# A change to a kernel

A Trainium2 kernel in raw Bass. Each change is traced through the code before it is run; then its result is given, and at the end why.

## The inputs

From the reference program:

~~~python
D_MODEL = 1024
BATCH = 1
SEQ = 256
DEPTH = 1
EPS = 1e-6
GRID_W = 64
D_MIX = D_MODEL
GLA_HEADS = 4
GLA_DK = 64
GLA_DV = 128
GLA_KEY_WIDTH = GLA_HEADS * GLA_DK
GLA_WIDTH = GLA_HEADS * GLA_DV
GLA_GATE_RANK = 16
GLA_GATE_NORM = 16.0
GLA_CHUNK = 64
ATT_HEADS = 8
ATT_KV_HEADS = 2
ATT_HEAD_DIM = 64
ATT_WIDTH = ATT_HEADS * ATT_HEAD_DIM
ATT_KV_WIDTH = ATT_KV_HEADS * ATT_HEAD_DIM
Q_BLOCK = 128
ROPE_THETA = 10000.0
N_GROUPS = 8
EXPERTS_PER_GROUP = 8
N_EXPERTS = N_GROUPS * EXPERTS_PER_GROUP
TOP_K = 2
D_EXPERT = 512
MOE_BLOCK = 128
IN_SIZES = (GLA_KEY_WIDTH, GLA_KEY_WIDTH, GLA_WIDTH, GLA_WIDTH,
            GLA_GATE_RANK, GLA_GATE_RANK,
            ATT_WIDTH, ATT_KV_WIDTH, ATT_KV_WIDTH)
D_IN = 2336
N_MEM = 256
NORM_EPS = 1e-6
NEG_INF = -1e30
MIX_WIDTH = D_MODEL
MOBA_WIDTH = MIX_WIDTH // 2
RET_WIDTH = MIX_WIDTH - MOBA_WIDTH
MOBA_HEAD_DIM = 64
MOBA_HEADS = MOBA_WIDTH // MOBA_HEAD_DIM
MOBA_BLOCK = 256
MOBA_TOPK = 3
MOBA_Q_BLOCK = 32
def setup_inputs(seed=0):
    out = dict(first_inputs(seed))
    for name, value in second_inputs(seed + 1).items():
        if name != "x":
            out[name + "_2"] = value
    return out
def setup_inputs(seed=0):
    import zlib
    import numpy as np
    out = dict(_drawn_inputs(seed))
    spreads = {}
    factors = {'gla_up_fwd_bias': 2.936,
     'gla_out_gain': 3.78,
     'q_norm_gain': 2.859,
     'k_norm_gain': 2.768,
     'b_group': 4.863,
     'b_expert': 5.897,
     'att_out_gain': 4.025,
     'norm2_gain': 2.816}
    for name, (base, spread) in spreads.items():
        noise = np.random.default_rng([zlib.crc32(name.encode()), seed]).standard_normal(out[name].shape)
        drawn = base * np.exp(spread * noise) if base else spread * noise
        out[name] = __import__('jax').numpy.asarray(drawn.astype(out[name].dtype))
    for name, factor in factors.items():
        out[name] = (out[name] * factor).astype(out[name].dtype)
    return out
~~~

## The kernel

This version passes the check below. Parts that the changes do not touch are left out, as marked.

~~~python
from contextlib import ExitStack
import numpy as np
import concourse.bass as bass
from concourse import mybir
F32 = mybir.dt.float32
I32 = mybir.dt.int32
ALU = mybir.AluOpType
ACT = mybir.ActivationFunctionType
AX = mybir.AxisListType
P = 128
SEQ, D = 256, 1024
TT = SEQ // P
# ... lines 13 to 16 left out
GQA_H, GQA_KV, HD = 8, 2, 64
# ... lines 18 to 27 left out
POST_RING = len(POST_SLOTS)
MOBA_H, RET_H, RET_DK, RET_DV = 8, 4, 64, 128
CROSS_H, CROSS_D = 4, 256
D_FF = 2816
KF = D_FF // P
# ... lines 33 to 39 stand in the diff
TOK = 32
BATCH = 4
NB = NE // BATCH
MAX_ROUNDS = SEQ // TOK
# ... lines 44 to 84 left out
    at, n = {}, 0
    for name, a in cols.items():
        at[name] = (n, n + a.shape[1])
# ... lines 88 to 111 left out
def build(nc, t_in, consts, out):
    c1_at, c2_at = consts["c1_at"], consts["c2_at"]
    with ExitStack() as ctx:
# ... lines 115 to 117 left out
        for signal, stages in (
                ("ss", "n1 mm att n2 fin pm om+pc oc+pf of"),
                ("rstd", "n1 mm gqa att n2 fin pm ret om+pc oc+pf of"),
                ("n", "mix mix2 pc pf"),
                ("tp", "n1 mm mix n2 pm mix2 pc pf"),
                ("Ta", "n1 mm mix n2 pm mix2 pc cmix pf"),
                ("Tv", "n1 mm mix n2 pm mix2 pc cmix pf")):
            base = 0
            for group in stages.split():
                names = group.split("+")
                for i, stage in enumerate(names):
                    counted[f"{stage}_{signal}"] = ("all_" + signal, base + i + 1 - len(names), len(names))
                base += (1 if group == "gqa" else TT) * len(names)
# ... lines 131 to 133 left out
        for signal, counts in (("mm", (10, 4, IN2_MM[6], 4, 9, 9)), ("ev0", (5, 2, IN2_EV[0][6], 2, 3, 3)),
                               ("ev1", (5, 2, IN2_EV[1][6], 2, 6, 6))):
            base = 0
            for stage, n in zip("in out in2 out2 cq co".split(), counts):
                if (stage, signal) != ("out", "ev0"):
                    counted[f"{stage}_{signal}"] = ("all_" + signal, base, 1)
                    base += n
        for signal in ("sc", "nm", "exp", "scaled", "ptp", "PT", "pv"):
            for stage, base in (("gqa", 0), ("moba", 8), ("cross", 14)):
# ... lines 143 to 149 stand in the diff
            counted[signal] = (name, base, 1)
        FIRST_QUARTERS = ("w1_first", "w1_second", "w1_third", "w1_in0")
        SUM_AT = {u: 4 * i for i, u in enumerate(IN2_SEVEN)}
        SUM_AT["cq"] = 4 * len(IN2_SEVEN)
        SUM_AT["co"] = SUM_AT["cq"] + 5
        counted["in2_T"], counted["down_T"] = ("down_T", 0, 1), ("down_T", SUM_AT["co"] + 5, 1)
        def in2_sum(u, part):
            return at("in2_T", SUM_AT[u] + 1 + ("t1", "t2", "b12", "t4", "rows").index(part))
        def cq_joined(part):
            return at("cq_ev1", 1 + ("u0", "P6", "P5", "P7", "P3", "P4").index(part))
        def co_joined(part):
            return at("co_ev1", 1 + ("P6", "P5", "P7", "P3", "u0", "P4").index(part))
# ... lines 162 to 170 left out
        def gs_at(stage, i):
            last = GU_SEVEN - 1
            if stage in ("p1", "silu11", "p7", "p5", "silu384"):
                return at("gs_act", 5 * i + 1 + ("p1", "silu11", "p7", "p5", "silu384").index(stage))
            if stage == "sums":
                return at("gs_dve", max(4 * i - 2, 1))
            return at("gs_dve", {"mult11": 4 * i + 3, "join": 4 * i + 4, "mult384": 4 * i + 5}[stage] - (i == last))
        for signal in ("moe_g", "moe_gu", "moe_d"):
            counted[signal] = (signal, 1, 1)
        def S(name):
            name = counted.get(name, (name,))[0]
            if name not in sems:
                sems[name] = ctx.enter_context(nc.semaphore(name))
            return sems[name]
        def at(name, value):
            _, base, stride = counted.get(name, (name, 0, 1))
            return S(name), base + stride * value
        ring = sb("ring", RING * SLOT)
        x = sb("x", TT * D).rearrange("p (t d) -> p t d", t=TT)
        xn = sb("xn", TT * D).rearrange("p (t d) -> p t d", t=TT)
# ... lines 191 to 194 left out
        big = sb("big", 6144)
        aux = sb("aux", 8192)
# ... lines 197 to 212 left out
        bank = [ctx.enter_context(nc.psum_tensor(f"bank{i}", [P, 512], F32)) for i in range(8)]
# ... lines 214 to 280 left out
        xn_flat = xn[:, :, :].rearrange("p t d -> p (t d)")
        c_kT = aux[:, 4096:6144].rearrange("p (k s) -> p k s", k=KD)
        c_v = aux[:, 0:2048].rearrange("p (t d) -> p t d", t=TT)
        mem = row_gain
        cv_weights = [aux[:, k * D:(k + 1) * D] for k in range(4)] + [xT_[:, 0:D], xT_[:, D:2 * D], mix_[:, 0:D], mix_[:, D:2 * D]]
        CV_COLS = CK_COLS = D // NB
        dead = c1_at["cum_f"][0]
        ck_weights = ([aux[:, 6144:7168], aux[:, 7168:8192], aux[:, 4096:5120], aux[:, 5120:6144], ck_rows[:, 0:D], ck_rows[:, D:2 * D],
                       row_gain[:, 0, :], c1[:, dead:dead + D]])
        moe_v = aux[:, 0:2 * D].rearrange("p (t d) -> p t d", t=TT)
        moe_k = aux[:, 6144:8192].rearrange("p (t d) -> p t d", t=TT)
# ... lines 292 to 294 left out
        mem_junk = aux[:, 1024:3072].rearrange("p (t d) -> p t d", t=TT)
# ... lines 296 to 300 left out
        in2_S = [aux[:, 2048 + 512 * m:2560 + 512 * m].rearrange("p (k s) -> p k s", k=4) for m in range(4)]
        in2_T = {1: [post_scratch[:, 1024 * m:1024 * (m + 1)] for m in range(3)]}
        in2_T[2] = in2_T[4] = [mix_[:, 0:1024], mix_[:, 1024:2048], c1[:, dead:dead + D]]
        in2_T[3] = in2_T[5] = [row_gain[:, 1, :], aux[:, 6144:7168], aux[:, 7168:8192]]
        in2_T["co"] = [big[:, 3072 + 1024 * m:3072 + 1024 * (m + 1)] for m in range(3)]
        in2_T["cq"] = [post_scratch[:, 1024 * m:1024 * (m + 1)] for m in range(1, 4)]
        SEVEN_UNIT = {"cq": 9, "co": 11}
# ... lines 308 to 316 left out
        probs2 = aux[:, 3072:3584].rearrange("p (i c) -> p i c", i=2)
        probsT2 = aux[:, 3584:4096].rearrange("p (i c) -> p i c", i=2)
        r_scores = post_scratch[:, 0:1536].rearrange("p (h c) -> p h c", h=RET_H)
        r_square = post_scratch[:, 2048:3072].rearrange("p (t c) -> p t c", t=TT)
        rope_tmp = xn_flat.rearrange("p (n t c) -> p n t c", n=4, t=TT)
        ret_o = xn_flat[:, 0:1024].rearrange("p (t c) -> p t c", t=TT)
        ret_g = xn_flat[:, 1024:2048].rearrange("p (t c) -> p t c", t=TT)
# ... lines 324 to 337 stand in the diff
        mem_rows = t_in["mem_2"][0].rearrange("(t p) d -> p t d", p=P)
        out_rows = out[0].rearrange("(t p) d -> p t d", p=P)
        def chunks(w):
            return w.rearrange("(k p) c -> p k c", p=P)
# ... lines 342 to 345 left out
        def cols_unit(w, c, signal, value):
            post.append((chunks(w)[:, :, c:c + 512], lambda s: s.rearrange("p (k c) -> p k c", k=KD), signal, value))
# ... lines 348 to 355 left out
        for u in range(N_GU):
            w = t_in["w_gate_up_2"][0]
            post.append(((chunks(w)[:, :, GU_COLS * u:GU_COLS * (u + 1)],
                          chunks(w)[:, :, D_FF + GU_COLS * u:D_FF + GU_COLS * (u + 1)]),
                         lambda s: s.rearrange("p (k w c) -> p k w c", k=KD, w=2),
                         *(("gu_mm", 2 * u + 2) if u < GU_FIRST else ("gs_mm", 7 * (u - GU_FIRST) + 7))))
        for n, kn in enumerate(DOWN_UNITS):
            post.append((chunks(t_in["w_down_2"][0])[:, 4 * n:4 * n + kn, :],
                         lambda s, m=kn: s[:, 0:m * D].rearrange("p (k c) -> p k c", k=m), "down_mm", n + 1))
        def in2_parts(u):
            w = post_slot(SEVEN_UNIT.get(u, u)).rearrange("p (j k n c) -> p j k n c", j=2, k=4, n=2)
            return ([w[:, j, :, n, :] for j in range(2) for n in range(2)],
                    [v.rearrange("p (k c) -> p k c", k=4) for v in in2_T[u]])
        def gate_up_parts(i):
            w = post_slot(12 + GU_FIRST + i).rearrange("p (j k w n c) -> p j k w n c", j=2, k=4, w=2, n=2)
            return ([w[:, j, :, :, n, :] for j in range(2) for n in range(2)],
                    [gs_T[i % 2][:, 1024 * m:1024 * (m + 1)].rearrange("p (k w c) -> p k w c", k=4, w=2) for m in range(3)])
        def gate_up_bank(i, m):
            return bank[(4 * (i + 1) + m) % 7][:, 0:SEQ]
        def gate_up_buffers(i):
            b = (xn_flat[:, 0:1536], aux[:, 6144:7680])[i % 2]
            return ([b[:, SEQ * m:SEQ * (m + 1)] for m in range(3)], b[:, 768:1536].rearrange("p (m w c) -> p m w c", m=3, w=2),
                    xn_flat[:, 1536 + P * (i % 2):1536 + P * (i % 2 + 1)])
        gs_T = [aux[:, 0:3072], aux[:, 3072:6144]]
        spare = c1[:, c1_at["cum_f"][0]:c1_at["cum_f"][0] + 1024]
        gs_S = [v.rearrange("p (k s) -> p k s", k=4) for v in (spare[:, 0:512], spare[:, 512:1024], row_gain[:, 1, 0:512], row_gain[:, 1, 512:1024])]
        gs_x = [[xT[:, 4 * j:4 * j + 4, t * P:(t + 1) * P] for j in range(2)] for t in range(TT)]
        def down_parts(n):
            h = DOWN_UNITS[n] // 2
            w = post_slot(G_DOWN + n)[:, 0:2 * h * D].rearrange("p (j k w c) -> p j k w c", j=2, k=h, w=2)
            sums = [down_T[n][:, 512 * h * i:512 * h * (i + 1)].rearrange("p (k c) -> p k c", k=h) for i in range(3)]
# ... lines 387 to 395 left out
        def post_wait(eng, u):
            eng.wait_ge(*at(f"w2_in{u % POST_RING}", 32 * (u // POST_RING + 1)))
        block = ctx.enter_context(nc.Block())
        @block.sync
        def _(sp):
            for t in range(TT):
                sp.dma_start(x[:, t, :], x_rows[:, t, :]).then_inc(S(f"x_in{t}"), 16)
            for g, (c, n) in enumerate(IN_UNITS):
                src = chunks(t_in["w_in"][0])[:, :, c:c + n]
                dst = slot(g)[:, 0:KD * n].rearrange("p (k c) -> p k c", k=KD)
                if g == 0:
                    for k, signal in enumerate(FIRST_QUARTERS):
                        sp.dma_start(dst[:, 2 * k:2 * k + 2, :], src[:, 2 * k:2 * k + 2, :]).then_inc(S(signal), 16)
# ... lines 409 to 431 left out
            def resident(dst, k, n, c, signal):
                sp.dma_start(dst.rearrange("p (k c) -> p k c", k=n), rows[:, k:k + n, c:c + D]).then_inc(S(signal), 16)
# ... lines 434 to 500 left out
        def _(pool):
# ... lines 502 to 517 left out
            def rstd(name, n, width, col, ready):
                pool.wait_ge(*at(f"{name}_ss", ready))
                pool.tensor_scalar(stat[:, col:col + n], stat[:, col:col + n], 1.0 / width, EPS, ALU.mult,
                                   ALU.add).then_inc(S("pool_chain"), 1)
# ... lines 522 to 580 left out
                rstd_tile("pf", t, 54)
            rstd_tile("of", 0, 56)
            pool.wait_ge(*at("last_ss", 2))
            pool.tensor_tensor(stat[:, 117:118], stat[:, 114:115], stat[:, 115:116], ALU.add).then_inc(S("pool_chain"), 1)
            pool.wait_ge(*at("pool_chain", pool_chain[0] + 1))
            pool.tensor_scalar(stat[:, 117:118], stat[:, 117:118], 1.0, EPS, ALU.mult, ALU.add).then_inc(S("pool_chain"), 1)
            pool.wait_ge(*at("pool_chain", pool_chain[0] + 2))
            pool.wait_ge(*at("last_ss", 3))
            pool.tensor_tensor(stat[:, 116:117], stat[:, 116:117], stat[:, 117:118], ALU.add).then_inc(S("pool_chain"), 1)
# ... lines 590 to 592 left out
        def _(pe):
            def transposes(name, src, t, b0=None):
                if b0 is None:
                    pe.wait_ge(*at(f"{name}_n", t + 1))
                    b0 = 4 + 2 * t
                for k in range(KD):
                    i = pe.transpose(bank[b0 + k // 4][:, (k % 4) * P:(k % 4 + 1) * P],
                                     src[:, t, k * P:(k + 1) * P], ident)
                i.then_inc(S(f"{name}_tp"), 1)
# ... lines 602 to 604 left out
            def wait_T(name, t):
                pe.wait_ge(*at(f"{name}_Ta", t + 1))
                pe.wait_ge(*at(f"{name}_Tv", t + 1))
# ... lines 608 to 965 left out
            with pe.Fori(0, rounds) as c, pe.Fori(0, NB) as b:
# ... lines 967 to 970 left out
                def hidden(part, q, dst, signal):
                    arrive(part, q)
                    w = slot(PRE_UNITS + MOE_UNITS.index((part, q))).rearrange("p (k c) -> p k c", k=KD)
                    for k in range(KD):
                        if (part, q, k) == ("gate", 0, 4):
                            pe.wait_ge(*at("moe_xg_v", it + 1))
                        for j in range(4):
                            i = pe.matmul(dst[TOK * j:TOK * (j + 1), 0:P], xg[:, k, TOK * q:TOK * (q + 1)],
                                          w[:, k, j * P:(j + 1) * P], start=(k == 0), stop=(k == KD - 1),
                                          tile_position=(0, TOK * j))
                    i.then_inc(S(signal), 1)
# ... lines 982 to 1041 left out
            def post_linear(name, T, lhsT, u, g):
                post_wait(pe, g)
                linear(name, T, lhsT, u, unit_of(g))
            def out_linear(name, T, g, next_T):
                for t in range(TT):
                    wait_T(T, t)
                    for u in range(2):
                        if t == 0:
                            post_wait(pe, g + u)
# ... lines 1051 to 1055 left out
            def in2_seven(u):
                (b11, b12, b21, b22), (t1, t2, t4) = in2_parts(u)
                s1, s2, s3, s4 = in2_S
                x00, x01, _, x11 = [gs_x[t][j] for t in range(TT) for j in range(2)]
                def block_product(b, left, right, first=True):
                    for k in range(4):
                        i = pe.matmul(in2_bank[u][b][:, 0:SEQ], left[:, k, :], right[:, k, :], start=(first and k == 0),
                                      stop=(k == 3), skip_group_check=not first)
                        if k == 3:
                            i.then_inc(S("in2_mm"), 1)
                        if k % 2 == 1:
                            yield
# ... lines 1068 to 1074 left out
                pe.wait_ge(*in2_sum(u, "t2"))
# ... lines 1076 to 1083 left out
                pe.wait_ge(*in2_sum(u, "b12"))
# ... lines 1085 to 1090 left out
                pe.wait_ge(*in2_sum(u, "t4"))
                yield from block_product(3, x11, t4, False)
            def in2_products():
                for u in range(6):
                    post_wait(pe, u)
# ... lines 1096 to 1228 left out
            post_wait(pe, 6)
# ... lines 1230 to 1242 left out
            post_wait(pe, 7)
# ... lines 1244 to 1255 left out
            def cq_products():
                (b11, b12, b21, b22), (t1, t2, t4) = in2_parts("cq")
                s1, s2, s3, s4 = in2_S
                x00, x01, _, x11 = [gs_x[t][j] for t in range(TT) for j in range(2)]
                def block_product(b, w, rows, first=True):
                    for m in range(2):
                        for k in range(4):
                            i = pe.matmul(bank[b][:, m * P:(m + 1) * P], w[:, k, m * P:(m + 1) * P], rows[:, k, :],
                                          start=(first and m == 0 and k == 0), stop=(k == 3), skip_group_check=True)
                    i.then_inc(S("cq_mm"), 1)
                wait_T("pc", 0)
                post_wait(pe, 8)
                linear_T("cq", 8, xT, 0, slice(0, P), None, out2_gone)
                post_wait(pe, 9)
                out2_gone(2)
                block_product(2, b11, x00)
                transposes("pc", xn, 1)
                pe.wait_ge(*at("cq_ev0", 1))
                block_product(2, b21, x01, False)
# ... lines 1275 to 1278 left out
                block_product(3, t2, s2)
                block_product(4, t1, s1)
                block_product(5, b12, s3)
                pe.wait_ge(*cq_joined("P5"))
                block_product(4, b22, s4, False)
                pe.wait_ge(*cq_joined("P7"))
                block_product(5, t4, x11, False)
            cq_products()
            pe.wait_ge(*at("ck_ev", 4))
# ... lines 1288 to 1294 stand in the diff
                        i = pe.matmul(bank[b][:, 0:SEQ], left[:, k, :], right[:, k, :], start=(first and k == 0),
                                      stop=(k == 3), skip_group_check=not first)
                    i.then_inc(S("co_mm"), 1)
                wait_T("cmix", 0)
                post_wait(pe, 11)
                block_product(3, x00, b11)
                post_wait(pe, 10)
                product("co", xT, 0, 0, unit_of(10))
                pe.wait_ge(*at("co_ev0", 1))
                block_product(3, x01, b21, False)
                wait_T("cmix", 1)
                pe.wait_ge(*in2_sum("co", "rows"))
                block_product(1, s2, t2)
                block_product(6, s1, t1)
                block_product(7, s3, b12)
                pe.wait_ge(*co_joined("P5"))
                block_product(6, s4, b22, False)
                product("co", xT, 0, 1, unit_of(10))
                transposes("pf", xn, 0)
                pe.wait_ge(*co_joined("P7"))
                block_product(7, x11, t4, False)
            co_products()
            def hidden(j, lo, hi):
                w = post_slot(12 + j // 2).rearrange("p (k w c) -> p k w c", k=KD, w=2)
                for gu in range(2):
                    for k in range(KD):
                        i = pe.matmul(bank[j % 4][:, gu * SEQ + lo:gu * SEQ + hi],
                                      w[:, k, gu, (j % 2) * P:(j % 2 + 1) * P],
# ... lines 1323 to 1345 stand in the diff
            def gate_up_products(i):
                (b11, b12, b21, b22), (t1, t2, t4) = gate_up_parts(i)
                s1, s2, s3, s4 = gs_S
                def block_product(m, left, right, first):
                    for k in range(4):
                        j = pe.matmul(gate_up_bank(i, m), left[:, k, :], right[:, k, :, :], start=(first and k == 0), stop=(k == 3),
                                      skip_group_check=not first)
                    j.then_inc(S("gs_mm"), 1)
                post_wait(pe, 12 + GU_FIRST + i)
# ... lines 1355 to 1375 stand in the diff
                w, (t1, t2, t4), (s1, s2, s3, s4), a = down_parts(n)
                left, right = {"P1": (a[0][0], w[:, 0, :, 0, :]), "P2": (a[0][1], w[:, 1, :, 0, :]), "P3": (s4, w[:, 1, :, 1, :]),
                               "P4": (a[1][1], t4), "P5": (s1, t1), "P6": (s2, t2), "P7": (s3, w[:, 0, :, 1, :])}[name]
                h = DOWN_UNITS[n] // 2
                for b, c in (P4_PARTS[lo:hi] if name == "P4" else [(DOWN_BANK[name], slice(0, 512))]):
# ... lines 1381 to 1384 left out
            for n in range(4):
                post_wait(pe, G_DOWN + n)
                pe.wait_ge(*at("ff_h", 4 * n + 4))
                pe.wait_ge(*at("down_T", n + 1))
                for name in DOWN_ORDER:
                    if (n, name) == (0, "P1"):
                        pe.wait_ge(*gs_at("join", GU_SEVEN - 2))
                    if (n, name) == (0, "P5"):
                        gate_up_turn(GU_SEVEN - 1)
                    if (n, name) == (0, "P4"):
                        pe.wait_ge(*at("ff_h", KF))
                    i = down_product(n, name)
                i.then_inc(S("down_mm"), 1)
            for n in (4, 5):
                post_wait(pe, G_DOWN + n)
                pe.wait_ge(*at("down_T", n + 1))
            for name in DOWN_ORDER[:-1]:
                down_product(4, name)
                down_product(5, name).then_inc(S("down_fin"), 1)
            for part in range(2):
                down_product(4, "P4", part, part + 1)
                down_product(5, "P4", part, part + 1).then_inc(S("down_fin"), 1)
        @block.scalar
        def _(act):
            A = nc.scalar.activation
            act_chain = [0]
            def link(i):
                i.then_inc(S("act_chain"), 1)
                act_chain[0] += 1
                act.wait_ge(*at("act_chain", act_chain[0]))
# ... lines 1415 to 1421 left out
            def evac_T(name, gain=None, dst=xT, tiles=range(TT), b0=(4, 6)):
                for t in tiles:
                    act.wait_ge(*at(f"{name}_tp", t + 1))
                    src = bank[b0[t]]
                    if gain is None:
                        i = A(dst[:, 0:4, t * P:(t + 1) * P], src[:, :].rearrange("p (k s) -> p k s", k=4), ACT.Copy)
                    else:
                        for k in range(4):
                            i = A(dst[:, k, t * P:(t + 1) * P], src[:, k * P:(k + 1) * P], ACT.Copy,
                                  scale=col_gain[:, gain, k:k + 1])
                    i.then_inc(S(f"{name}_Ta"), 1)
# ... lines 1433 to 1525 left out
            def silu_gate(t):
                act.wait_ge(*at(f"in_ev{t}", 5))
                A(gla_sg[:, t, :], proj[:, t, C_GG:C_GG + 512], ACT.Silu).then_inc(S("gg_silu"), 1)
# ... lines 1529 to 1557 left out
            with act.Fori(0, rounds) as c, act.Fori(0, NB) as b:
# ... lines 1559 to 1561 left out
                for q in range(BATCH):
# ... lines 1563 to 1571 left out
                    A(eg[:, q % 2, :], bank[q % 2][:, 0:P], ACT.Silu).then_inc(S("moe_e"), 1)
# ... lines 1573 to 1646 left out
            def gate(t):
                in2_ready(act, t, 5)
                A(ret_g[:, t, :], proj2[:, t, C_RG:C_RG + 512], ACT.Silu).then_inc(S("rg_silu"), 1)
# ... lines 1650 to 1665 left out
            def y_square(name, of, col, t):
                if name == "co":
                    act.wait_ge(*co_joined("P4" if t else "P3"))
                    act.wait_ge(*at("co_ev0", 3))
                else:
                    act.wait_ge(*at(f"{name}_ev{t}", 2))
                square(of, y, col, xn, t)
            def co_evac():
                act.wait_ge(*at("co_mm", 1))
                A(y[:, 0, 768:1024], bank[3][:, 0:SEQ], ACT.Copy)
                A(y[:, 1, 512:768], bank[3][:, 0:SEQ], ACT.Copy).then_inc(S("co_ev0"), 1)
                act.wait_ge(*at("co_mm", 2))
                A(y[:, 0, 0:512], bank[2][:, :], ACT.Copy).then_inc(S("co_ev0"), 1)
                act.wait_ge(*at("co_mm", 3))
                A(y[:, 0, 512:768], bank[3][:, 0:SEQ], ACT.Copy).then_inc(S("co_ev0"), 1)
            def y_and_next(name, of, col, nx, next_col, gain):
                if name == "co":
# ... lines 1683 to 1685 left out
                for t in range(TT):
                    y_square(name, of, col, t)
                    act.wait_ge(*at(f"{of}_x", t + 1))
                    square(nx, x, next_col, mix, t)
                    if (name, t) == ("out2", 1):
# ... lines 1691 to 1697 stand in the diff
                return c_qT[:, 4 + 2 * n:6 + 2 * n, t * P:(t + 1) * P]
            y_and_next("out2", "om", 48, "pc", 50, 3)
            act.wait_ge(*at("cq_mm", 2))
            A(cq_block(0, 0), bank_pair(2), ACT.Copy, scale=CROSS_D ** -0.5).then_inc(S("cq_ev0"), 1)
# ... lines 1702 to 1707 left out
            for n in range(TT * CROSS_H):
                act.wait_ge(*at("cross_nm", n + 1))
                if n >= 2:
                    act.wait_ge(*at("cross_ptp", n - 1))
                A(probs2[:, n % 2, :], bank[2 + n % 2][:, 0:SEQ], ACT.Exp, bias=negmax[:, n:n + 1],
                  accum_out=esum[:, n:n + 1]).then_inc(S("cross_exp"), 1)
                if n == 6:
# ... lines 1715 to 1723 stand in the diff
                A(quads[:, :, 0, :], quads[:, :, 0, :], ACT.Silu).then_inc(S("gs_act"), 1)
            def gate_up_turned(i):
# ... lines 1726 to 1738 stand in the diff
                A(e11, gate_up_bank(i, 0)[:, 0:P], ACT.Silu).then_inc(S("gs_act"), 1)
                act.wait_ge(*at("gs_mm", 7 * i + 4))
                A(p7, gate_up_bank(i, 2), ACT.Copy).then_inc(S("gs_act"), 1)
                if i >= 1:
                    gate_up_turned(i - 1)
                act.wait_ge(*at("gs_mm", 7 * i + 5))
# ... lines 1745 to 1747 left out
            act.wait_ge(*at("down_fin", 1))
            A(down_p1, DOWN_BANK["P1"][:, :], ACT.Copy).then_inc(S("down_p1"), 1)
            y_square("down", "of", 56, 0)
            for n, c in enumerate(LAST_PARTS):
                act.wait_ge(*at("down_ev1", n + 1))
                A(xn[:, 1, c], y[:, 1, c], ACT.Square, scale=D ** -0.5, accum_out=stat[:, 114 + n:115 + n]).then_inc(S("last_ss"), 1)
        @block.vector
        def _(dve):
            V = nc.vector
            dve_chain = [0]
            V.memset(xn[:, 0, 0:P], 0.0).then_inc(S("clock_in"), 1)
            def link(i):
                i.then_inc(S("dve_chain"), 1)
                dve_chain[0] += 1
                dve.wait_ge(*at("dve_chain", dve_chain[0]))
            def scaled(name, src, col, gain=None, dst=xn, signal=None, tiles=range(TT)):
                for t in tiles:
                    dve.wait_ge(*at(f"{name}_rstd", t + 1))
                    r = stat[:, col + t:col + t + 1]
                    if gain is None:
                        i = V.tensor_scalar(dst[:, t, :], src[:, t, :], r, None, ALU.mult)
                    else:
                        i = V.scalar_tensor_tensor(dst[:, t, :], src[:, t, :], r, gain, ALU.mult, ALU.mult)
                    i.then_inc(S(signal or f"{name}_n"), 1)
            def evac_T(name, gain=None, dst=xT, tiles=range(TT), b0=(4, 6)):
                for t in tiles:
                    dve.wait_ge(*at(f"{name}_tp", t + 1))
                    src = bank[b0[t] + 1]
                    if gain is None:
                        i = V.tensor_copy(dst[:, 4:8, t * P:(t + 1) * P], src[:, :].rearrange("p (k s) -> p k s", k=4))
                    else:
                        i = V.tensor_tensor(dst[:, 4:8, t * P:(t + 1) * P], src[:, :].rearrange("p (k s) -> p k s", k=4),
                                            col_gain[:, gain, 4:8].unsqueeze(2).to_broadcast([P, 4, P]), ALU.mult)
                    i.then_inc(S(f"{name}_Tv"), 1)
# ... lines 1782 to 1812 left out
            for a, b, g in ((0, GQA_H, 0), (GQA_H, NH, HD)):
                gain = qk_gain[:, g:g + HD].unsqueeze(1).unsqueeze(1).to_broadcast([P, TT, b - a, HD])
                i = V.tensor_tensor(qk[:, :, a:b, :], qk[:, :, a:b, :], gain, ALU.mult)
            link(i)
            for t in range(TT):
                dve.wait_ge(*at("gate_ln", t + 1))
                V.scalar_tensor_tensor(la[:, t, :], bank[6 + t][:, :], 0.0, gate_tmp[:, 0, t, :], ALU.min,
                                       ALU.subtract).then_inc(S("la"), 1)
# ... lines 1821 to 1889 left out
            def att_fold_squares(t):
# ... lines 1891 to 1893 left out
                V.tensor_tensor(q[:, 0, :], q[:, 0, :], q[:, 1, :], ALU.add).then_inc(S("att_folded"), 1)
# ... lines 1895 to 1901 left out
            def gla_squares_sum(t):
                dve.wait_ge(*at("gla_sq", 2 * (t + 1)))
                V.tensor_reduce(stat[:, 8 + 4 * t:12 + 4 * t], gate_tmp[:, 1, t, :].rearrange("p (h d) -> p h d", h=GLA_H),
                                AX.X, ALU.add).then_inc(S("gla_ss"), 1)
# ... lines 1906 to 2024 left out
            V.tensor_tensor(rg[0], lg, over(rs[0], NG), ALU.subtract).then_inc(S("route_d"), 1)
# ... lines 2026 to 2038 left out
            V.tensor_tensor(r8[2], r8[0], over(rs[1], EPG), ALU.subtract).then_inc(S("route_d"), 1)
# ... lines 2040 to 2060 left out
            with dve.Fori(0, rounds) as c:
                with dve.Fori(0, NB) as b:
# ... lines 2063 to 2093 left out
                    for n in range(4):
# ... lines 2095 to 2097 left out
                        V.tensor_tensor(xs, xs, bank[n][:, :], ALU.add).then_inc(S("moe_xadd"), 1)
                V.memset(first_round, 0.0)
                V.tensor_scalar(slots_now, slots_now, float(TOK), None, ALU.add).then_inc(S("moe_round"), 1)
# ... lines 2101 to 2114 left out
            evac_T("pm", 1)
            scaled("fin", x, 6, row_gain[:, 1, :], x, "x_final")
            def in2_sums(u, *parts):
                (b11, b12, b21, b22), (t1, t2, t4) = in2_parts(u)
                for part in parts:
                    if part == "t1":
                        post_wait(dve, SEVEN_UNIT.get(u, u))
                        V.tensor_tensor(t1, b12, b11, ALU.subtract).then_inc(S("in2_T"), 1)
                    elif part == "t2":
                        dve.wait_ge(*in2_sum(u, "t1"))
                        V.tensor_tensor(t2, b22, t1, ALU.subtract).then_inc(S("in2_T"), 1)
                    elif part == "b12":
                        V.tensor_tensor(b12, b22, b12, ALU.subtract).then_inc(S("in2_T"), 1)
                    else:
                        dve.wait_ge(*in2_sum(u, "t2"))
                        V.tensor_tensor(t4, b21, t2, ALU.subtract).then_inc(S("in2_T"), 1)
            def in2_seven(u, part):
                c, r = IN2_UNITS[u], [in2_scale[:, t:t + 1] for t in range(TT)]
                c12, c21, c22 = proj2[:, 0, c + SEQ:c + 2 * SEQ], proj2[:, 1, c:c + SEQ], proj2[:, 1, c + SEQ:c + 2 * SEQ]
                def joined(dst, b, s, a):
                    return V.scalar_tensor_tensor(dst, in2_bank[u][b][:, 0:SEQ], s, a, ALU.mult, ALU.add)
# ... lines 2136 to 2140 left out
                elif part == "P5":
# ... lines 2142 to 2144 left out
                elif part == "P7":
                    dve.wait_ge(*at("in2_mm", IN2_MM[u] + 5))
                    dve.wait_ge(*at("in2_ev1", IN2_EV[1][u] + 2))
                    joined(c22, 3, r[1], c22).then_inc(S("in2_ev1"), 1)
                elif part == "P3":
                    dve.wait_ge(*at("in2_mm", IN2_MM[u] + 6))
                    joined(c12, 2, r[0], c12).then_inc(S("in2_ev1"), 1)
# ... lines 2152 to 2162 stand in the diff
                return V.tensor_tensor(s4, gs_x[0][1], s2, ALU.subtract)
            row_sums("pm")
            in2_sums(1, "t1", "t2", "b12", "t4")
            def in2_evac(u):
# ... lines 2167 to 2172 left out
            def rope(c0, nh, hw, name, between=None):
# ... lines 2174 to 2183 left out
                link(V.tensor_tensor(lo, tmp[0], tmp[1], ALU.subtract))
                V.tensor_tensor(hi, tmp[2], tmp[3], ALU.add).then_inc(S("rope"), 1)
            def moba_max(n):
# ... lines 2187 to 2192 left out
                link(V.tensor_tensor(p, bank[2 + n % 2][:, :].rearrange("p (j s) -> p j s", s=w),
                                     C2("causal", 2 * P - w, 2 * P).unsqueeze(1).to_broadcast([P, len(heads), w]), ALU.add))
# ... lines 2195 to 2298 left out
            for t in range(TT):
                dve.wait_ge(*at("ret_sq", t + 1))
                V.tensor_reduce(stat[:, 40 + RET_H * t:40 + RET_H * (t + 1)],
                                r_square[:, t, :].rearrange("p (h d) -> p h d", h=RET_H), AX.X, ALU.add).then_inc(S("ret_ss"), 1)
# ... lines 2303 to 2318 left out
            def gained(ev, row, t):
                if ev == "co":
                    dve.wait_ge(*at("co_ev0", 3))
                    dve.wait_ge(*co_joined("P4" if t else "P3"))
# ... lines 2323 to 2326 left out
            def add_normed(of, col, signal, t, parts=1):
                dve.wait_ge(*at(f"{of}_rstd", t + 1))
                for n in range(parts):
                    c = slice(n * D // parts, (n + 1) * D // parts)
                    V.scalar_tensor_tensor(x[:, t, c], y_gained[:, c], stat[:, col + t:col + t + 1], x[:, t, c],
                                           ALU.mult, ALU.add).then_inc(S(signal), 1)
            c12, c21, c22 = y[:, 0, 768:1024], y[:, 1, 512:768], y[:, 1, 768:1024]
            def co_join(part):
                def joined(dst, b, a):
                    return V.tensor_tensor(dst, a, bank[b][:, 0:SEQ], ALU.add)
                if part == "P6":
                    dve.wait_ge(*at("co_mm", 4))
                    dve.wait_ge(*at("co_ev0", 1))
                    joined(c12, 1, c12)
                    joined(c21, 1, c21).then_inc(S("co_ev1"), 1)
                elif part == "P5":
                    dve.wait_ge(*at("co_mm", 5))
                    dve.wait_ge(*co_joined("P6"))
                    joined(c22, 6, c21).then_inc(S("co_ev1"), 1)
                elif part == "P7":
                    dve.wait_ge(*at("co_mm", 6))
                    dve.wait_ge(*co_joined("P5"))
# ... lines 2349 to 2372 left out
            row_sums("pc").then_inc(S("in2_T"), 1)
# ... lines 2374 to 2376 left out
            def cq_join(part):
# ... lines 2378 to 2386 left out
                elif part == "P5":
# ... lines 2388 to 2390 left out
                elif part == "P7":
# ... lines 2392 to 2394 left out
                elif part == "P3":
# ... lines 2396 to 2412 left out
            for n in range(units + lag):
# ... lines 2414 to 2421 left out
                if n >= lag:
                    m = n - lag
                    dve.wait_ge(*at("cross_ptp", m + 1))
                    if m >= 2:
# ... lines 2426 to 2432 stand in the diff
                _, _, (s1, s2, s3, s4), a = down_parts(n)
                dve.wait_ge(*at("ff_h", 4 * n + DOWN_UNITS[n]))
                V.tensor_tensor(s3, a[0][0], a[1][0], ALU.subtract)
                link(V.tensor_tensor(s1, a[1][0], a[1][1], ALU.add))
                link(V.tensor_tensor(s2, s1, a[0][0], ALU.subtract))
                V.tensor_tensor(s4, a[0][1], s2, ALU.subtract)
            def down_sums(n):
                w, (t1, t2, t4), _, _ = down_parts(n)
                post_wait(dve, G_DOWN + n)
                if n < 2:
                    dve.wait_ge(*at("gs_mm", 7 * (GU_SEVEN - 1 + n)))
                elif n < 5:
                    dve.wait_ge(*at("down_mm", n - 1))
                b11, b12, b21, b22 = w[:, 0, :, 0, :], w[:, 0, :, 1, :], w[:, 1, :, 0, :], w[:, 1, :, 1, :]
                link(V.tensor_tensor(t1, b12, b11, ALU.subtract))
# ... lines 2448 to 2480 stand in the diff
                V.tensor_tensor(quads[:, :, 0, :], quads[:, :, 0, :], quads[:, :, 1, :], ALU.mult).then_inc(S("gs_dve"), 1)
            for i in range(GU_SEVEN):
                (p1, p7, p5), quads, e11 = gate_up_buffers(i)
                c12, c21, c22 = (quads[:, m, :, :].rearrange("p w c -> p (w c)") for m in range(3))
                more = i + 1 < GU_SEVEN
                if more:
                    gate_up_sums(i + 1, 0)
                if i >= 1:
# ... lines 2489 to 2495 stand in the diff
                    gate_up_sums(i + 1, 2)
                    gate_up_sums(i + 1, 3)
                else:
                    down_sums(0)
                dve.wait_ge(*gs_at("silu11", i))
                V.tensor_tensor(e11, e11, gate_up_bank(i, 0)[:, P:2 * P], ALU.mult).then_inc(S("gs_dve"), 1)
                dve.wait_ge(*gs_at("p7", i))
# ... lines 2503 to 2510 stand in the diff
                V.tensor_tensor(c12, p1, gate_up_bank(i, 3), ALU.add).then_inc(S("gs_dve"), 1)
            gate_up_gate(GU_SEVEN - 1)
            down_sums(1)
            for n in (4, 5):
                down_rows(n)
            for n in range(2, len(DOWN_UNITS)):
                down_sums(n)
            def down_join(dst, a, b, ready, signal=None):
                dve.wait_ge(*at("down_fin", ready))
                i = V.tensor_tensor(dst, a, b, ALU.add)
                if signal:
                    i.then_inc(S(signal), 1)
                else:
                    link(i)
            p = {name: b[:, :] for name, b in DOWN_BANK.items()}
# ... lines 2526 to 2565 left out
~~~

## The check

Each version is built for the chip and then run in the instruction-level simulator with its race detector on. The run must end, and the outputs must be finite and agree with the reference within bounds. A version can fail by a data race, a semaphore race, a deadlock, NaN or inf, wrong values, a read of memory that it has not written, or a refusal by the build. The simulator fills memory that was never written with NaN and refuses most reads of bytes that still belong to an earlier tile. The race detector takes semaphore waits and drains, with what follows from them, as order. Queue order serves between TensorE's matmuls and transposes, except in the row-tile case below; on another engine it does not order a compute instruction's write after an earlier compute instruction's read, whatever the distance. It also counts as data races, when nothing orders them, two engines on one PSUM bank and 32-partition quadrant, reads included; two matmuls from different row tiles of one tiling mode into one bank and quadrant; and two Pool instructions in which different Q7 cores both read or both write the same 16 partitions, the cores being counted from each operand's start partition. A wait on an engine's compute instruction covers its earlier compute instructions. Most reads of SBUF or PSUM bytes last written under another tensor's name are refused, padding included.

## Change 1, to the kernel above

~~~diff
--- before.py
+++ after.py
@@ -33,7 +33,7 @@
 GU_COLS = 256
 N_GU = D_FF // GU_COLS
 G_DOWN = 12 + N_GU
-GU_FIRST = 2
+GU_FIRST = 1
 GU_SEVEN = N_GU - GU_FIRST
 DOWN_UNITS = [4, 4, 4, 4, 4, 2]
 RING, SLOT = 6, 4096
@@ -143,7 +143,7 @@
                 counted[f"{stage}_{signal}"] = ("attention_" + signal, base, 1)
         for signal, name in (("gs_mm", "sc"), ("gs_tp", "ptp"), ("gs_act", "exp"), ("gs_dve", "PT")):
             counted[signal] = ("attention_" + name, 22, 1)
-        for signal, base in (("gu_mm", 0), ("down_mm", 4), ("down_fin", 8)):
+        for signal, base in (("gu_mm", 0), ("down_mm", 2 * GU_FIRST), ("down_fin", 2 * GU_FIRST + 4)):
             counted[signal] = ("ffn_mm", base, 1)
         for signal, name, base in (("w1_second", "late_in0", 0), ("w1_third", "late_in1", 0),
                                    ("w2_in3", "late_in0", 16), ("w2_in4", "late_in1", 16)):
@@ -324,14 +324,15 @@
         y = mix
         c_qT = big[:, 0:2048].rearrange("p (k s) -> p k s", k=KD)
         ffT = big[:, 0:KF * SEQ].rearrange("p (k s) -> p k s", k=KF)
-        down_T = 2 * [aux[:, 3072:6144], aux[:, 0:3072]] + [aux[:, 3072:6144], aux[:, 6144:7680]]
+        down_T = 2 * [aux[:, 0:3072], aux[:, 3072:6144]] + [aux[:, 0:3072], aux[:, 6144:7680]]
         down_S = [post_scratch[:, 1024 * n:1024 * (n + 1)] for n in range(4)] + [c2[:, 0:1024], c2[:, 1024:1536]]
         down_p1 = c2[:, 1536:2048]
         down_V, down_Q, down_R = row_gain[:, 1, 0:512], row_gain[:, 1, 512:1024], big[:, 5632:6144]
         y_gained = post_scratch[:, 0:D]
-        ff_e = xn_flat[:, 0:1024].rearrange("p (i c) -> p i c", i=4)
+        ff_e = big[:, 5632:6144].rearrange("p (i c) -> p i c", i=2)
+        co_S = [big[:, 512 * m:512 * (m + 1)].rearrange("p (k s) -> p k s", k=4) for m in range(4)]
         DOWN_ORDER = ("P1", "P2", "P6", "P5", "P3", "P7", "P4")
-        DOWN_BANK = {name: bank[b] for name, b in zip(DOWN_ORDER, (5, 6, 0, 1, 2, 3, 4))}
+        DOWN_BANK = {name: bank[b] for name, b in zip(DOWN_ORDER, (2, 3, 4, 5, 6, 0, 1))}
         P4_PARTS = [(DOWN_BANK["P4"], slice(0, 256)), (bank[7], slice(256, 512))]
         LAST_PARTS = [slice(512, 1024), slice(0, 256), slice(256, 512)]
         x_rows = t_in["x"][0].rearrange("(t p) d -> p t d", p=P)
@@ -1288,7 +1289,7 @@
             cross_attention(2)
             def co_products():
                 (b11, b12, b21, b22), (t1, t2, t4) = in2_parts("co")
-                s1, s2, s3, s4 = in2_S
+                s1, s2, s3, s4 = co_S
                 x00, x01, _, x11 = [gs_x[t][j] for t in range(TT) for j in range(2)]
                 def block_product(b, left, right, first=True):
                     for k in range(4):
@@ -1323,23 +1324,12 @@
                                       xT[:, k, lo:hi], start=(k == 0), stop=(k == KD - 1))
                 if hi == SEQ:
                     i.then_inc(S("gu_mm"), 1)
-            wait_T("pf", 0)
-            for j in range(4):
-                if j % 2 == 0:
-                    post_wait(pe, 12 + j // 2)
-                pe.wait_ge(*(co_joined("u0") if j < 2 else at("co_ev0", j)))
-                hidden(j, 0, P)
-                if j == 1:
-                    transposes("pf", xn, 1)
-            wait_T("pf", 1)
-            for j in range(4):
-                hidden(j, P, SEQ)
             def gate_up_turn(i):
                 _, quads, e11 = gate_up_buffers(i)
                 pe.wait_ge(*gs_at("mult384", i))
                 pe.wait_ge(*gs_at("mult11", i))
                 if i >= 1:
-                    pe.wait_ge(*at("ff_h", 4 + 2 * i))
+                    pe.wait_ge(*at("ff_h", 2 * GU_FIRST + 2 * i))
                 for m, h in enumerate((e11, quads[:, 1, 0, :], quads[:, 0, 0, :], quads[:, 2, 0, :])):
                     k = pe.transpose(bank[7][:, m * P:(m + 1) * P], h, ident)
                 k.then_inc(S("gs_tp"), 1)
@@ -1355,21 +1345,33 @@
                 if i >= 2:
                     pe.wait_ge(*gs_at("join", i - 2))
                 block_product(0, gs_x[0][0], b11, True)
+                if i == 0:
+                    transposes("pf", xn, 1)
+                    pe.wait_ge(*gs_at("p1", 0))
+                    block_product(0, gs_x[0][1], b21, False)
+                    wait_T("pf", 1)
+                    for j in range(2 * GU_FIRST):
+                        hidden(j, P, SEQ)
                 pe.wait_ge(*gs_at("sums", i))
                 block_product(1, s2, t2, True)
-                pe.wait_ge(*gs_at("p1", i))
-                block_product(0, gs_x[0][1], b21, False)
                 if i >= 1:
+                    pe.wait_ge(*gs_at("p1", i))
+                    block_product(0, gs_x[0][1], b21, False)
                     gate_up_turn(i - 1)
                 block_product(2, s3, b12, True)
                 if i >= 1:
                     pe.wait_ge(*gs_at("mult11", i - 1))
-                pe.wait_ge(*at("ff_h", 4))
+                pe.wait_ge(*at("ff_h", 2 * GU_FIRST))
                 block_product(3, s1, t1, True)
                 pe.wait_ge(*gs_at("p7", i))
                 block_product(2, gs_x[1][1], t4, False)
                 pe.wait_ge(*gs_at("p5", i))
                 block_product(3, s4, b22, False)
+            wait_T("pf", 0)
+            post_wait(pe, 12)
+            pe.wait_ge(*co_joined("u0"))
+            for j in range(2 * GU_FIRST):
+                hidden(j, 0, P)
             for i in range(GU_SEVEN):
                 gate_up_products(i)
             def down_product(n, name, lo=0, hi=2):
@@ -1691,7 +1693,8 @@
                         act.wait_ge(*at("cq_mm", 1))
                         A(cq_block(0, 1), bank_pair(2), ACT.Copy, scale=CROSS_D ** -0.5)
                         A(cq_block(1, 0), bank_pair(2), ACT.Copy, scale=CROSS_D ** -0.5).then_inc(S("cq_ev0"), 1)
-                    evac_T(nx, gain, tiles=(t,))
+                    if (name, t) != ("co", 1):
+                        evac_T(nx, gain, tiles=(t,))
             def bank_pair(b):
                 return bank[b][:, 0:SEQ].rearrange("p (m s) -> p m s", m=2)
             def cq_block(t, n):
@@ -1715,9 +1718,6 @@
                     cross_evac(0)
             cross_evac(1)
             y_and_next("co", "oc", 52, "pf", 54, 4)
-            for j in range(4):
-                act.wait_ge(*at("gu_mm", j + 1))
-                A(ff_e[:, j % 4, :], bank[j % 4][:, 0:SEQ], ACT.Silu).then_inc(S("ff_silu"), 1)
             def gate_up_rest(i):
                 quads = gate_up_buffers(i)[1]
                 act.wait_ge(*gs_at("join", i))
@@ -1726,13 +1726,17 @@
                 j = 2 * (GU_FIRST + i)
                 act.wait_ge(*at("gs_tp", i + 1))
                 A(ffT[:, j:j + 2, :].rearrange("p k s -> p (k s)"), bank[7][:, :], ACT.Copy).then_inc(S("ff_h"), 2)
-            act.wait_ge(*at("ff_h", 4))
             for i in range(GU_SEVEN):
                 (p1, p7, p5), _, e11 = gate_up_buffers(i)
                 if i >= 1:
                     gate_up_rest(i - 1)
                 act.wait_ge(*at("gs_mm", 7 * i + 1))
                 A(p1, gate_up_bank(i, 0), ACT.Copy).then_inc(S("gs_act"), 1)
+                if i == 0:
+                    evac_T("pf", 4, tiles=(1,))
+                    for j in range(2 * GU_FIRST):
+                        act.wait_ge(*at("gu_mm", j + 1))
+                        A(ff_e[:, j, :], bank[j][:, 0:SEQ], ACT.Silu).then_inc(S("ff_silu"), 1)
                 act.wait_ge(*at("gs_mm", 7 * i + 3))
                 if i >= 2:
                     act.wait_ge(*at("gs_tp", i - 1))
@@ -2152,11 +2156,11 @@
                 else:
                     dve.wait_ge(*at("in2_mm", IN2_MM[u] + 7))
                     joined(c21, 3, r[1], c21).then_inc(S("in2_ev1"), 1)
-            def row_sums(name):
+            def row_sums(name, sums=in2_S):
                 for t in range(TT):
                     dve.wait_ge(*at(f"{name}_Ta", t + 1))
                     dve.wait_ge(*at(f"{name}_Tv", t + 1))
-                s1, s2, s3, s4 = in2_S
+                s1, s2, s3, s4 = sums
                 V.tensor_tensor(s3, gs_x[0][0], gs_x[1][0], ALU.subtract)
                 link(V.tensor_tensor(s1, gs_x[1][0], gs_x[1][1], ALU.add))
                 link(V.tensor_tensor(s2, s1, gs_x[0][0], ALU.subtract))
@@ -2426,7 +2430,24 @@
                         dve.wait_ge(*at("cross_pv", m - 1))
                     V.tensor_copy(probsT2[:, m % 2, :], bank[6 + m % 2][:, 0:SEQ]).then_inc(S("cross_PT"), 1)
             cross_evac(1)
-            row_sums("cmix").then_inc(S("in2_T"), 1)
+            row_sums("cmix", co_S).then_inc(S("in2_T"), 1)
+            def gate_up_sums(i, part):
+                (b11, b12, b21, b22), (t1, t2, t4) = gate_up_parts(i)
+                if part == 0:
+                    post_wait(dve, 12 + GU_FIRST + i)
+                    if i >= 2:
+                        dve.wait_ge(*at("gs_mm", 7 * i - 7))
+                    link(V.tensor_tensor(t1, b12, b11, ALU.subtract))
+                elif part == 1:
+                    link(V.tensor_tensor(t2, b22, t1, ALU.subtract))
+                elif part == 2:
+                    V.tensor_tensor(b12, b22, b12, ALU.subtract)
+                elif i == 0:
+                    link(V.tensor_tensor(t4, b21, t2, ALU.subtract))
+                else:
+                    V.tensor_tensor(t4, b21, t2, ALU.subtract).then_inc(S("gs_dve"), 1)
+            for part in range(4):
+                gate_up_sums(0, part)
             dve.wait_ge(*at("postcross_in", 16))
             y_and_next("co", "oc", 52, 1, "pf", 54, 4)
             def down_rows(n):
@@ -2448,33 +2469,10 @@
                 link(V.tensor_tensor(t2, b22, t1, ALU.subtract))
                 V.tensor_tensor(b12, b22, b12, ALU.subtract)
                 V.tensor_tensor(t4, b21, t2, ALU.subtract).then_inc(S("down_T"), 1)
-            def gate_up_sums(i, part):
-                (b11, b12, b21, b22), (t1, t2, t4) = gate_up_parts(i)
-                if part == 0:
-                    post_wait(dve, 12 + GU_FIRST + i)
-                    if i >= 2:
-                        dve.wait_ge(*at("gs_mm", 7 * i - 7))
-                    link(V.tensor_tensor(t1, b12, b11, ALU.subtract))
-                elif part == 1:
-                    link(V.tensor_tensor(t2, b22, t1, ALU.subtract))
-                elif part == 2:
-                    V.tensor_tensor(b12, b22, b12, ALU.subtract)
-                else:
-                    V.tensor_tensor(t4, b21, t2, ALU.subtract).then_inc(S("gs_dve"), 1)
-            for t in range(TT):
-                dve.wait_ge(*at("pf_Ta", t + 1))
-                dve.wait_ge(*at("pf_Tv", t + 1))
-            s1, s2, s3, s4 = gs_S
-            V.tensor_tensor(s3, gs_x[0][0], gs_x[1][0], ALU.subtract)
-            link(V.tensor_tensor(s1, gs_x[1][0], gs_x[1][1], ALU.add))
-            link(V.tensor_tensor(s2, s1, gs_x[0][0], ALU.subtract))
-            V.tensor_tensor(s4, gs_x[0][1], s2, ALU.subtract)
-            for part in range(4):
-                gate_up_sums(0, part)
-            for j in range(4):
+            row_sums("pf", gs_S).then_inc(S("gs_dve"), 1)
+            for j in range(2 * GU_FIRST):
                 dve.wait_ge(*at("ff_silu", j + 1))
-                V.tensor_tensor(ffT[:, j, :], ff_e[:, j % 4, :], bank[j % 4][:, SEQ:2 * SEQ], ALU.mult).then_inc(S("ff_h"), 1)
-            down_rows(0)
+                V.tensor_tensor(ffT[:, j, :], ff_e[:, j, :], bank[j][:, SEQ:2 * SEQ], ALU.mult).then_inc(S("ff_h"), 1)
             def gate_up_gate(i):
                 quads = gate_up_buffers(i)[1]
                 dve.wait_ge(*gs_at("silu384", i))
@@ -2489,7 +2487,7 @@
                     gate_up_gate(i - 1)
                 if more:
                     gate_up_sums(i + 1, 1)
-                dve.wait_ge(*at("gs_mm", 7 * i + 2))
+                dve.wait_ge(*at("gs_mm", 7 * i + (2 if i else 3)))
                 dve.wait_ge(*gs_at("p1", i))
                 link(V.tensor_tensor(p1, p1, gate_up_bank(i, 1), ALU.add))
                 if more:
@@ -2503,8 +2501,8 @@
                 link(V.tensor_tensor(p7, p7, p1, ALU.add))
                 dve.wait_ge(*gs_at("p5", i))
                 V.tensor_tensor(c22, p7, p5, ALU.add)
-                if i % 2 == 1 and i >= 3:
-                    down_rows((i - 1) // 2)
+                if i % 2 == 0 and i >= 2:
+                    down_rows(i // 2 - 1)
                 dve.wait_ge(*at("gs_mm", 7 * i + 6))
                 V.tensor_tensor(c21, p1, gate_up_bank(i, 2), ALU.add)
                 dve.wait_ge(*at("gs_mm", 7 * i + 7))
~~~

### Trace

1. Hunks in order.
- GU_FIRST 2→1, so GU_SEVEN = 10.
- `ffn_mm` bases: down_mm 2, down_fin 6.
- down_T slots swapped; ff_e moves to big[5632:6144]; co_S new at big[0:2048]; DOWN_BANK becomes 2,3,4,5,6,0,1.
- PE co products use co_S. The old hidden block goes and returns before the gate-up loop; at i=0 it is split, with the tile 1 `pf` transposes inside. Waits become `2 * GU_FIRST`.
- ACT: the tile 1 `pf` evac moves after p1(0), with the two Silus behind it; `act.wait_ge(*at("ff_h", 4))` goes.
- DVE: row_sums takes a target; gate_up_sums(0) moves before the co output; the gs_dve increment moves to row_sums; first wait 7i+3 at i=0; down_rows moves to even i.

2. Constants. KF = 22, N_GU = 11. gu_mm counts 2, down_mm counts 4 (n=0..3), so down_fin at 6 fits. ff_h: DVE adds 2, ACT adds 2 in each of 10 turns, giving 22 = KF. Unit 12 is released at gu_mm 2 and unit 13 at gs_mm 7. These agree.

3. gs_dve by hand. row_sums gives 1 = sums(0). At i=0, `gate_up_sums(1, 3)` gives 2 = sums(1), mult11 3, join 4. At i=1, the gate gives 5 = mult384(0), then sums(2) = 6. In the last trip, i=9, no sums are added: mult384(8) = 37, mult11 38, join 39, mult384 40, which match the `- (i == last)` formula. row_sums returns the s4 instruction, so then_inc is valid, and that wait also covers the earlier s1 to s3 and the t sums.

4. gs_mm by hand. At i=0, PE issues m0 (1), m0 second (2), m1 (3), m2 (4), m3 (5), m2 second (6), m3 second (7). DVE reads bank m1 after 3. For i≥1 the order is m0, m1, m0 second, so 7i+2 fits. ACT waits 7i+3 for Silu of m0: at i=0 the second m0 product is number 2, already covered.

5. Does co_S overwrite live c_qT? row_sums("cmix") waits cmix_Ta and cmix_Tv at 2, after the PE pv matmuls of both tiles of the cross output. PE finishes matmuls in program order, so the score reads of c_qT and the pv reads of c_v are over. PE reads co_S only after `in2_sum("co", "rows")`. Closed.

6. Early gate_up_sums(0) writes aux[0:3072]. Its former contents are c_v (0:2048) and in2_S s1, s2 (2048:3072). c_v is finished by step 5; cq products used in2_S before cross attention. co no longer uses in2_S, so no reader remains. b12 of unit 13 is changed in place after the t1 and t2 links; PE's reads of it come after sums(0), while b11 and b21 are left unchanged. This closes too.

7. Could `post_wait(dve, 13)` deadlock? w2_in3 and w2_in4 exist, so the ring has at least five slots, and unit 13 waits for unit 8 (cq) or earlier. Those matmuls precede cross attention. The SP lines themselves are left out; the printed release signals show no cycle.

8. New order for pf tile 1. PE: wait_T(pf,0), hidden tile 0 into banks 0 and 1, m0 into bank 4, then transposes into banks 6 and 7. ACT: evac tile 0, p1 after gs_mm 1, then evac tile 1. DVE's own tile 1 evac needs pf_tp 2, which needs pf_n 2, which does not need ACT's p1. PE's second m0 needs p1(0), which needs only gs_mm 1. row_sums needs pf_Ta 2, next on ACT. PE's hidden tile 1 needs only wait_T(pf,1), giving gu_mm 1 and 2; Silus follow, then ff_h 2. No cycle. The increments of the shared Ta counter keep their order.

9. Does p1(0) at xn_flat[0:256] hit data still being read? xn tile 0 was read by transposes("pf", xn, 0), issued before gs_mm 1. Tile 1 begins at 1024; p1 stays below 256. e11 (from 1536) and quads (768:1536) are written after gs_mm 3 or later, past the tile 1 transposes. No overlap in time.

10. Bank hazards at the start. i=0 uses banks 4,5,6,0. Banks 4 and 5 were evacuated by wait_T(pf,0). Bank 6 held P5/P3 of co, joined before pf_n 2, then pf tile 1, evacuated before m2. Bank 7 held P7/P4 of co; pf_n 2 requires the P4 join. Bank 0 is rewritten after `at("ff_h", 2 * GU_FIRST)`, so Silu and the DVE multiply have finished. That same wait frees bank 1 for i=1. Banks 2 and 3 were read for co_ev0 2 and 3, before pf_n. The accumulation in bank 4 is not cleared between halves: transposes go to banks 6 and 7, hidden to banks 0 and 1, and p1 is read before the second half by `gs_at("p1", 0)`.

11. ff_e lies on the end of co's t4 (big[5120:6144]). ACT writes ff_e after gu_mm 1, which follows the last co product. Two 256-wide entries fill 512 columns. ffT[:,0:2] overlies co_S and is written after ff_silu, ordered the same way.

12. Removed ACT wait on ff_h 4: is the shared ff_h now racing? ACT's first increment follows gs_tp 1; PE issued that after waiting ff_h 2 in i=0. The DVE increments are ordered ahead of it.

13. End of the loop. i=9 uses gs_T[1] and banks (40+m)%7 = 5,6,0,1; i=8 uses 1,2,3,4. down_sums(0) writes aux[0:3072] after gs_mm 63, the end of i=8; down_sums(1) writes 3072:6144 after 70. P1, P2, P6 use banks 2,3,4, guarded by join(8); P5, P3, P7 and P4 use 5,6,0,1 after the turn of i=9, which waits mult384(9). P4's bank 7 part waits ff_h 22.

14. down_T[5] = aux[6144:7680] now holds the last trip's buffers (i=9 odd), and down_sums(5) has no wait of its own. down_sums(4) just before it waited down_mm 3, and PE transposed i=9 inside n=0. PE had also waited for mult384(9), after ACT and DVE were through with them. Ordered.

15. down_rows: i=2,4,6,8 give n=0..3, needing ff_h 4,8,12,16. For n=3 that is turn 6, done by ACT in trip 7, before DVE needs anything from trip 8 onward. down_rows(4) needs 20, turn 8 in trip 9; down_rows(5) needs 22, turn 9, whose PE inputs come from gate_up_gate(9), sums(0) and earlier work. post_scratch[0:1024], y_gained, was last read before pf_n 2.

16. No fault is met in the printed lines. The riskiest new access is the last buffers in aux[6144:7680] being overwritten by down_sums(5), closed by `dve.wait_ge(*at("down_mm", n - 1))` at n=4; the early write of aux[0:3072] is closed by the cmix waits. The remaining risk is in the omitted SP and tail lines. The forecast is that it passes.

Verdict before the run: it passes the check (chance of passing: 86 in 100).

### Result

The version passed the check. It also gave the right result on a Trainium2 chip.

## Why change 1 passed

A near version failed with a data race:

~~~text
PsumBankConflict: PSUM bank conflict (core 0): PE WRITE(bank5) and the earlier DVE READ(bank5) both use PSUM bank 5, partitions 0-31, and nothing orders them: the earlier instruction is DVE instruction #956 and engine PE is only synchronized with DVE instructions through #955.
Prior Instruction I-4826 : DVE TensorTensor wait:S[attention_exp]>=69 out=[dt.float32@xn_set+1664:[[2048, 128], [1, 128]]] in=[dt.float32@xn_set+1664:[[2048, 128], [1, 128]], dt.float32@bank5_set+128:[[512, 128], [1, 128]]] op=AluOpType.mult  update:S[attention_PT]++1
[cut]
~~~

From that version to this one:

~~~diff
--- before.py
+++ after.py
@@ -333,5 +333,5 @@
         co_S = [big[:, 512 * m:512 * (m + 1)].rearrange("p (k s) -> p k s", k=4) for m in range(4)]
         DOWN_ORDER = ("P1", "P2", "P6", "P5", "P3", "P7", "P4")
-        DOWN_BANK = {name: bank[b] for name, b in zip(DOWN_ORDER, (5, 6, 0, 1, 2, 3, 4))}
+        DOWN_BANK = {name: bank[b] for name, b in zip(DOWN_ORDER, (2, 3, 4, 5, 6, 0, 1))}
         P4_PARTS = [(DOWN_BANK["P4"], slice(0, 256)), (bank[7], slice(256, 512))]
         LAST_PARTS = [slice(512, 1024), slice(0, 256), slice(256, 512)]
~~~

The easiest place to break was the hand-over from the last gate-up trip to the down products. `GU_FIRST = 1` makes `GU_SEVEN` 10, so the last trip is i=9. `gate_up_bank` gives it banks 5, 6, 0, 1, and gives i=8 banks 1, 2, 3, 4. Before P1 of n=0, PE waits only for `gs_at("join", GU_SEVEN - 2)`, the join of i=8, besides the weights, `ff_h` and `down_T`.

The new `DOWN_BANK` puts P1, P2 and P6 on banks 2, 3, 4, whose i=8 readers are done by that join. P5, P3, P7 and P4 take 5, 6, 0, 1, after `gate_up_turn(GU_SEVEN - 1)` has waited for `mult384` of i=9.

The near version kept P1 on bank 5. The message's DVE multiply reads bank 5 and xn at 1664, which is 1536 + 128: e11 of an odd trip. Its wait of 69 is 22 + 47, `silu11` of i=9, so it is mult11 of i=9. That instruction directly follows `down_sums(0)`, whose `down_T` increment PE had waited for; this fits "only synchronized with DVE instructions through #955". The bank rule comes from the check and the message; the Trainium skill's PSUM page also makes two engines on one bank and quadrant a collision.

The trace in hindsight. The forecast was right. Step 13 decided it: banks 2, 3, 4 behind the join of i=8, banks 5, 6, 0, 1 behind the turn of i=9, the very placement whose absence failed nearby. Step 16 ranked aux[6144:7680] as the riskiest access instead; that hazard is closed as step 14 argued.

Step 14 is false in "has no wait of its own": `down_sums(5)` does run `post_wait(dve, G_DOWN + n)`; what it lacks is a `gs_mm` or `down_mm` wait.

Step 7 rested on the left-out SP lines and an inferred ring size; the pass settles that no deadlock arose there.

To carry over. When a change alters the trip count of a loop that rotates PSUM banks, recompute the banks of the last two trips, and check that the first products after the loop use only banks whose readers their printed waits cover.
